# A change to a kernel

A Trainium2 kernel in Tile for eight cores. Each change is traced through the code before it is run; then its result is given, and at the end why.

## The inputs

From the reference program:

~~~python
D_MODEL = 1024
BATCH = 1
SEQ = 1024
DEPTH = 1
CHUNK = 64
D_MIX = D_MODEL
D_CONV = D_MIX // 2
CONV_GROUPS = 8
CONV_WIDTH = 31
HEAD_DIM = 64
N_HEADS = (D_MIX - D_CONV) // HEAD_DIM
N_KV = 2
GROUP = N_HEADS // N_KV
WINDOW = 128
WINDOW_CHUNKS = WINDOW // CHUNK
IN_COLS = 2 * D_CONV + N_HEADS * HEAD_DIM + 2 * N_KV * HEAD_DIM
N_EXPERTS = 32
TOP_K = 4
D_FF = D_MODEL
SWIGLU_LIMIT = 7.0
SWIGLU_ALPHA = 1.702
EXPERT_BLOCK = 128
EPS = 1e-5
kernel_name = "hybrid_conformer_swa_sink_moe_block"
_drawn_inputs = setup_float32
def setup_float32(seed: int = 0) -> dict:
    key = jax.random.key(0)
    ks = jax.random.split(key, 20)
    f32 = jnp.float32
    nrm = lambda k, shape, s: jax.random.normal(k, shape, f32) * s
    return {
        "x": nrm(ks[0], (BATCH, SEQ, D_MODEL), 1.0),
        "norm1_g": 1.0 + nrm(ks[1], (D_MODEL,), 0.02),
        "w_in": nrm(ks[2], (D_MODEL, IN_COLS), D_MODEL ** -0.5),
        "conv_w": nrm(ks[3], (CONV_WIDTH, D_CONV), CONV_WIDTH ** -0.5),
        "conv_b": nrm(ks[4], (D_CONV,), 0.02),
        "conv_ln_g": 1.0 + nrm(ks[5], (D_CONV,), 0.02),
        "conv_ln_b": nrm(ks[6], (D_CONV,), 0.02),
        "q_norm_g": 1.0 + nrm(ks[7], (HEAD_DIM,), 0.02),
        "k_norm_g": 1.0 + nrm(ks[8], (HEAD_DIM,), 0.02),
        "sinks": nrm(ks[9], (N_HEADS,), 1.0),
        "w_out": nrm(ks[10], (D_MIX, D_MODEL), D_MIX ** -0.5),
        "norm2_g": 1.0 + nrm(ks[11], (D_MODEL,), 0.02),
        "router_w": nrm(ks[12], (D_MODEL, N_EXPERTS), D_MODEL ** -0.5),
        "router_b": nrm(ks[13], (N_EXPERTS,), 0.01),
        "w1": nrm(ks[14], (N_EXPERTS, D_MODEL, 2 * D_FF), D_MODEL ** -0.5),
        "b1": nrm(ks[15], (N_EXPERTS, 2 * D_FF), 0.02),
        "w2": nrm(ks[16], (N_EXPERTS, D_FF, D_MODEL), D_FF ** -0.5),
        "b2": nrm(ks[17], (N_EXPERTS, D_MODEL), 0.02),
    }
def setup_float32(seed=0):
    import zlib
    import numpy as np
    out = dict(_drawn_inputs(seed))
    spreads = {}
    factors = {'q_norm_g': 6.055, 'k_norm_g': 3.577, 'sinks': 4.121, 'b1': 5.498, 'b2': 6.289}
    for name, (base, spread) in spreads.items():
        noise = np.random.default_rng([zlib.crc32(name.encode()), seed]).standard_normal(out[name].shape)
        drawn = base * np.exp(spread * noise) if base else spread * noise
        out[name] = __import__('jax').numpy.asarray(drawn.astype(out[name].dtype))
    for name, factor in factors.items():
        out[name] = (out[name] * factor).astype(out[name].dtype)
    return out
def setup_inputs():
    return {k: jnp.asarray(v).astype(jnp.bfloat16) for k, v in setup_float32(0).items()}
~~~

## The kernel

This version passes the check below.

~~~python
import numpy as np
import ml_dtypes
import concourse.bass as bass
from concourse import mybir
from concourse.kernels.custom_comms.mesh import (
    tile_mesh_allgather_device,
    tile_mesh_einops_device,
)
BF = mybir.dt.bfloat16
F32 = mybir.dt.float32
U32 = mybir.dt.uint32
AF = mybir.ActivationFunctionType
OP = mybir.AluOpType
AX = mybir.AxisListType
ALL = ("core_a", "core_b", "hbm")
GROUPS = [list(range(8))]
EPS = 1e-5
W = 32
NE = 4
def input_shard_spec():
    return {
        "w1": (ALL, None, None),
        "b1": (ALL, None),
        "w2": (ALL, None, None),
    }
def kernel(tc, ins, outs):
    nc = tc.nc
    out = outs[0]
    PS = bass.MemoryType.PSUM
    V, S, P, T, G = nc.vector, nc.scalar, nc.sync, nc.tensor, nc.gpsimd
    bfc = np.zeros((128, 128 + 128 + 32 + 128), np.float32)
    bfc[:, 0:128] = np.eye(128)
    bfc[:, 128:256] = np.triu(np.ones((128, 128)), 1)
    bfc[:, 256:288] = np.arange(32)[None, :]
    bfc[:, 288:416] = 1.0
    c_bf = nc.inline_tensor(bfc.astype(ml_dtypes.bfloat16), name="c_bf")
    fl = np.ones((8, 64, 1), np.float32)
    fl[0] = 0.0
    c_fl = nc.inline_tensor(fl, name="c_fl")
    mk = np.zeros((8, 128), np.float32)
    mk[0, 0:64] = -1e30
    c_mk = nc.inline_tensor(mk.astype(ml_dtypes.bfloat16), name="c_mk")
    pid = nc.sync.partition_id()
    from contextlib import ExitStack
    with ExitStack() as es:
        big = es.enter_context(tc.tile_pool(name="big", bufs=1))
        wk = es.enter_context(tc.tile_pool(name="wk", bufs=1))
        tmp = es.enter_context(tc.tile_pool(name="tmp", bufs=2))
        pa = es.enter_context(tc.tile_pool(name="pa", bufs=5, space=PS))
        pcp = es.enter_context(tc.tile_pool(name="pcp", bufs=1, space=PS))
        pt = es.enter_context(tc.tile_pool(name="pt", bufs=2, space=PS))
        def bank():
            return pa.tile([128, 512], F32, name="bank")
        def tbank():
            return pt.tile([128, 1024], BF, name="tbank")
        K48 = 49152
        R1 = K48 + 32768
        F = 2 * K48
        M = 3 * K48 + 32768
        xb = big.tile([128, 1024], BF, name="xb", offset=M)
        xa = big.tile([128, 1024], BF, name="xa", offset=F + 30720)
        P.dma_start(out=xb[:], in_=ins["x"][0, bass.ds(pid * 128, 128), :])
        hoff = (pid * 128 + 960) % 1024
        P.dma_start(out=xa[0:64, :], in_=ins["x"][0, bass.ds(hoff, 64), :])
        P.dma_start(out=xa[64:128, :], in_=ins["x"][0, bass.ds(pid * 128, 64), :])
        cb = wk.tile([128, 416], BF, name="cb")
        S.dma_start(out=cb[:], in_=c_bf[:])
        ident, tri, iota, ones = cb[:, 0:128], cb[:, 128:256], cb[:, 256:288], cb[:, 288:416]
        rowsA = wk.tile([82, 128], BF, name="rowsA")
        rowsB = wk.tile([124, 128], BF, name="rowsB")
        V.memset(rowsA[:], 0.0)
        S.dma_start(out=rowsB[:], in_=ins["conv_w"][:, :].flatten().rearrange("(r c) -> r c", c=128))
        S.dma_start(out=rowsA[0:8, :], in_=ins["norm1_g"][:].rearrange("(r c) -> r c", c=128))
        G.dma_start(out=rowsA[80:81, 0:64], in_=ins["q_norm_g"][:].rearrange("(r c) -> r c", r=1))
        G.dma_start(out=rowsA[81:82, 0:64], in_=ins["k_norm_g"][:].rearrange("(r c) -> r c", r=1))
        G.dma_start(out=rowsA[8:16, :], in_=ins["norm2_g"][:].rearrange("(r c) -> r c", c=128))
        G.dma_start(out=rowsA[16:80, :], in_=ins["b1"][:, :].flatten().rearrange("(r c) -> r c", c=128))
        w_qkv = big.tile([128, 8, 768], BF, name="w_qkv", offset=F)
        w_cv = big.tile([128, 8, 1024], BF, name="w_cv", offset=F + 12288)
        w_o = big.tile([128, 8, 1024], BF, name="w_o", offset=F + 32768)
        win = ins["w_in"].rearrange("(k p) f -> p k f", p=128)
        P.dma_start(out=w_qkv[:, 0:4, :], in_=win[:, 0:4, 1024:1792])
        P.dma_start(out=w_qkv[:, 4:8, :], in_=win[:, 4:8, 1024:1792])
        flag = wk.tile([64, 1], F32, name="flag")
        mrow = wk.tile([1, 128], BF, name="mrow")
        P.dma_start(out=flag[:], in_=c_fl[bass.ds(pid, 1), :, :].rearrange("o p f -> (o p) f"))
        P.dma_start(out=mrow[:], in_=c_mk[bass.ds(pid, 1), :])
        P.dma_start(out=w_cv[:, 0:4, :], in_=win[:, 0:4, 0:1024])
        P.dma_start(out=w_cv[:, 4:8, :], in_=win[:, 4:8, 0:1024])
        sinkr = wk.tile([128, 4], BF, name="sinkr")
        sk = ins["sinks"][:].rearrange("(a b) -> b a", b=2)
        with nc.allow_non_contiguous_dma(reason="tiny"):
            G.dma_start(out=sinkr[0:64, :], in_=sk[0:1, :].partition_broadcast(64))
            G.dma_start(out=sinkr[64:128, :], in_=sk[1:2, :].partition_broadcast(64))
        cvb = wk.tile([1, 512], BF, name="cvb")
        G.dma_start(out=cvb[:], in_=ins["conv_b"][:].rearrange("(r c) -> r c", r=1))
        lngb = big.tile([128, 2, 512], BF, name="lngb", offset=M + 14336)
        G.dma_start(out=lngb[:, 0, :], in_=ins["conv_ln_g"][:].rearrange("(r c) -> r c", r=1).partition_broadcast(128))
        G.dma_start(out=lngb[:, 1, :], in_=ins["conv_ln_b"][:].rearrange("(r c) -> r c", r=1).partition_broadcast(128))
        rwt = wk.tile([128, 8, 32], BF, name="rwt")
        G.dma_start(out=rwt[:], in_=ins["router_w"].rearrange("(k p) f -> p k f", p=128))
        rbt = wk.tile([128, 32], BF, name="rbt")
        G.dma_start(out=rbt[:], in_=ins["router_b"][:].rearrange("(r c) -> r c", r=1).partition_broadcast(128))
        b2t = big.tile([32, 1024], BF, name="b2t", offset=M + 16384)
        G.dma_start(out=b2t[:], in_=ins["b2"][:, :])
        P.dma_start(out=w_o[:], in_=ins["w_out"].rearrange("(k p) f -> p k f", p=128))
        w1t, w2t = [], []
        for e in range(NE):
            base = (e % 3) * K48
            a = big.tile([128, 8, 2048], BF, name=f"w1_{e}", offset=base)
            b = big.tile([128, 8, 1024], BF, name=f"w2_{e}", offset=base + 32768)
            w1t.append(a)
            w2t.append(b)
        def load_w1(e):
            src1 = ins["w1"][e].rearrange("(k p) f -> p k f", p=128)
            for k in range(8):
                P.dma_start(out=w1t[e][:, k, :], in_=src1[:, k, :])
        def load_w2(e):
            src2 = ins["w2"][e].rearrange("(k p) f -> p k f", p=128)
            for k in range(4):
                P.dma_start(out=w2t[e][:, 2 * k:2 * k + 2, :], in_=src2[:, 2 * k:2 * k + 2, :])
        load_w1(0)
        load_w2(0)
        load_w1(1)
        nhalf = wk.tile([128, 16], F32, name="nhalf")
        V.memset(nhalf[:], -0.5)
        onesf = wk.tile([128, 128], F32, name="onesf")
        V.memset(onesf[:], 1.0)
        identf = wk.tile([128, 128], F32, name="identf")
        V.tensor_copy(identf[:], ident)
        def mean_square(src, name):
            junk = big.tile([128, 1024], BF, name="junk", offset=F + 28672)
            ss = wk.tile([128, 1], F32, name="ss_" + name)
            S.activation(out=junk[:], in_=src, func=AF.Square, accum_out=ss[:])
            V.tensor_scalar(out=ss[:], in0=ss[:], scalar1=1.0 / 1024, scalar2=EPS, op0=OP.mult, op1=OP.add)
            r = wk.tile([128, 1], F32, name="r_" + name)
            G.tensor_tensor(out=r[:], in0=ss[:], in1=nhalf[:, 0:1], op=OP.pow)
            return ss, r
        vA = wk.tile([128, 82], F32, name="vA")
        vB = wk.tile([128, 124], BF, name="vB")
        tb = tbank()
        T.transpose(tb[:, 0:8], rowsA[0:8, :], ident[0:8, 0:8])
        g1m = wk.tile([128, 8], F32, name="g1m")
        V.tensor_scalar(out=g1m[:], in0=tb[:, 0:8], scalar1=-1.0, scalar2=None, op0=OP.add)
        uh = big.tile([128, 8, 192], BF, name="uh", offset=R1)
        ul = big.tile([128, 8, 192], BF, name="ul", offset=R1 + 3072)
        uc = big.tile([128, 8, 160], BF, name="uc", offset=R1 + 6144)
        tb = tbank()
        for k in range(8):
            T.transpose(tb[:, k * 128:(k + 1) * 128], xb[:, k * 128:(k + 1) * 128], ident)
        t3 = tb[:].rearrange("p (k c) -> p k c", k=8)
        S.activation(out=uh[:, :, 64:192], in_=t3, func=AF.Copy)
        V.tensor_tensor(out=ul[:, :, 64:192], in0=uh[:, :, 64:192], in1=g1m[:].unsqueeze(2).to_broadcast([128, 8, 128]), op=OP.mult)
        tb = tbank()
        for k in range(8):
            T.transpose(tb[:, k * 64:(k + 1) * 64], xa[0:64, k * 128:(k + 1) * 128], ident[0:64, 0:64])
        t3 = tb[:, 0:512].rearrange("p (k c) -> p k c", k=8)
        S.activation(out=uh[:, :, 0:64], in_=t3, func=AF.Copy)
        V.tensor_tensor(out=ul[:, :, 0:64], in0=uh[:, :, 0:64], in1=g1m[:].unsqueeze(2).to_broadcast([128, 8, 64]), op=OP.mult)
        V.tensor_tensor(out=uc[:], in0=uh[:, :, 32:192], in1=ul[:, :, 32:192], op=OP.add)
        msb, rb = mean_square(xb[:], "xb")
        msa, ra = mean_square(xa[:], "xa")
        psq, pskB, pskA = bank(), bank(), bank()
        for i, u in enumerate((uh, ul)):
            for k in range(8):
                f = dict(start=(i == 0 and k == 0), stop=(i == 1 and k == 7))
                T.matmul(pskB[:, 0:256], lhsT=u[:, k, 64:192], rhs=w_qkv[:, k, 512:768], **f)
                T.matmul(psq[:, 0:512], lhsT=u[:, k, 64:192], rhs=w_qkv[:, k, 0:512], **f)
                T.matmul(pskA[:, 0:256], lhsT=u[:, k, 0:128], rhs=w_qkv[:, k, 512:768], **f)
        ssq = wk.tile([128, 12], F32, name="ssq")
        sq = big.tile([128, 512], F32, name="sq", offset=M + 12288)
        sq2 = big.tile([128, 256], F32, name="sq2", offset=R1 + 15104)
        S.activation(out=sq2[:, 0:128], in_=pskA[:, 0:128], func=AF.Square)
        S.activation(out=sq2[:, 128:256], in_=pskB[:, 0:128], func=AF.Square)
        V.tensor_reduce(out=ssq[:, 8:12], in_=sq2[:].rearrange("p (h d) -> p h d", d=64), axis=AX.X, op=OP.add)
        S.activation(out=sq[:], in_=psq[:, 0:512], func=AF.Square)
        V.tensor_reduce(out=ssq[:, 0:8], in_=sq[:].rearrange("p (h d) -> p h d", d=64), axis=AX.X, op=OP.add)
        e2 = wk.tile([128, 2], F32, name="e2")
        V.tensor_scalar(out=e2[:, 0:1], in0=msa[:], scalar1=EPS, scalar2=None, op0=OP.mult)
        V.tensor_scalar(out=e2[:, 1:2], in0=msb[:], scalar1=EPS, scalar2=None, op0=OP.mult)
        rq = wk.tile([128, 12], F32, name="rq")
        V.tensor_scalar(out=ssq[:, 8:10], in0=ssq[:, 8:10], scalar1=1.0 / 64, scalar2=e2[:, 0:1], op0=OP.mult, op1=OP.add)
        V.tensor_scalar(out=ssq[:, 10:12], in0=ssq[:, 10:12], scalar1=1.0 / 64, scalar2=e2[:, 1:2], op0=OP.mult, op1=OP.add)
        V.tensor_scalar(out=ssq[:, 0:8], in0=ssq[:, 0:8], scalar1=1.0 / 64, scalar2=e2[:, 1:2], op0=OP.mult, op1=OP.add)
        G.tensor_tensor(out=rq[:, 8:12], in0=ssq[:, 8:12], in1=nhalf[:, 0:4], op=OP.pow)
        G.tensor_tensor(out=rq[:, 0:8], in0=ssq[:, 0:8], in1=nhalf[:, 0:8], op=OP.pow)
        qn = big.tile([128, 8, 64], F32, name="qn", offset=R1 + 9984)
        kn = big.tile([128, 2, 2, 64], F32, name="kn", offset=R1 + 12032)
        for i, ps in enumerate((pskA, pskB)):
            V.tensor_tensor(out=kn[:, i], in0=ps[:, 0:128].rearrange("p (h d) -> p h d", d=64),
                            in1=rq[:, 8 + 2 * i:10 + 2 * i].unsqueeze(2).to_broadcast([128, 2, 64]), op=OP.mult)
        V.tensor_tensor(out=qn[:], in0=psq[:, 0:512].rearrange("p (h d) -> p h d", d=64),
                        in1=rq[:, 0:8].unsqueeze(2).to_broadcast([128, 8, 64]), op=OP.mult)
        vv = []
        for i, (ps, r) in enumerate(((pskA, ra), (pskB, rb))):
            t = wk.tile([128, 2, 2, 64], BF, name=f"v{i}")
            S.activation(out=t[:], in_=ps[:, 128:256].rearrange("p (g d) -> p g d", g=2).unsqueeze(2).to_broadcast([128, 2, 2, 64]),
                         func=AF.Copy, scale=r[:])
            vv.append(t)
        tb = tbank()
        T.transpose(tb[:, 0:82], rowsA[:], ident[0:82, 0:82])
        T.transpose(tb[:, 128:252], rowsB[:], ident[0:124, 0:124])
        V.tensor_copy(vB[:], tb[:, 128:252])
        V.tensor_copy(vA[:], tb[:, 0:82])
        g2T = vA[:, 8:16]
        gqk = wk.tile([64, 1], F32, name="gqk")
        V.tensor_scalar(out=gqk[:], in0=vA[0:64, 80:81], scalar1=vA[0:64, 81:82], scalar2=0.125, op0=OP.mult, op1=OP.mult)
        sinkf = wk.tile([128, 4], F32, name="sinkf")
        V.tensor_copy(sinkf[:], sinkr[:])
        kT = big.tile([64, 2, 2, 128], F32, name="kT", offset=R1 + 4096)
        qT = big.tile([64, 2, 8, 64], F32, name="qT", offset=R1)
        tk = bank()
        for i in range(4):
            T.transpose(tk[0:64, i * 128:(i + 1) * 128], kn[:, i // 2, i % 2, :], identf[:])
        V.tensor_scalar(out=kT[:].rearrange("p a g c -> p (a g c)"), in0=tk[0:64, 0:512], scalar1=gqk[:], scalar2=None, op0=OP.mult)
        for hh in range(2):
            tq = bank()
            for h in range(4):
                T.transpose(tq[0:64, h * 128:(h + 1) * 128], qn[:, hh * 4 + h, :], identf[:])
            S.activation(out=qT[:, :, hh * 4:(hh + 1) * 4, :].rearrange("p c h t -> p h c t"),
                         in_=tq[0:64, :].rearrange("p (h c t) -> p h c t", h=4, c=2), func=AF.Copy)
        dgb = wk.tile([128, 128], F32, name="dgb")
        dga = wk.tile([64, 64], F32, name="dga")
        V.tensor_scalar(out=dgb[:], in0=identf[:], scalar1=rb[:], scalar2=0.5, op0=OP.mult, op1=OP.mult)
        V.tensor_scalar(out=dga[:], in0=identf[0:64, 0:64], scalar1=ra[0:64, :], scalar2=0.5, op0=OP.mult, op1=OP.mult)
        V.tensor_scalar(out=dga[:], in0=dga[:], scalar1=flag[:], scalar2=None, op0=OP.mult)
        pb = bank()
        T.matmul(pb[:, 32:160], lhsT=onesf[:], rhs=dgb[:], start=True, stop=True)
        T.matmul(pb[:, 0:32], lhsT=onesf[0:64, :], rhs=dga[:, 32:64], start=True, stop=True)
        rbh = wk.tile([128, 160], F32, name="rbh")
        S.activation(out=rbh[:], in_=pb[:, 0:160], func=AF.Copy)
        z = big.tile([128, 4, 160], BF, name="z", offset=R1 + 8704)
        for cp in range(2):
            pv, pg = bank(), bank()
            for part, ps in enumerate((pv, pg)):
                for c2 in range(2):
                    col = part * 512 + (cp * 2 + c2) * 128
                    for k in range(8):
                        T.matmul(ps[:, c2 * 160:(c2 + 1) * 160], lhsT=w_cv[:, k, col:col + 128], rhs=uc[:, k, :],
                                 start=(k == 0), stop=(k == 7))
            gs = big.tile([128, 2, 160], F32, name=f"gs{cp}", offset=F + 9216 + 1280 * cp)
            rb2 = rbh[:].unsqueeze(1).to_broadcast([128, 2, 160])
            V.tensor_tensor(out=gs[:], in0=pg[:, 0:320].rearrange("p (c t) -> p c t", c=2), in1=rb2, op=OP.mult)
            S.activation(out=gs[:], in_=gs[:], func=AF.Tanh)
            V.scalar_tensor_tensor(out=gs[:], in0=gs[:], scalar=1.0, in1=rb2, op0=OP.add, op1=OP.mult)
            V.tensor_tensor(out=z[:, cp * 2:cp * 2 + 2, :], in0=gs[:], in1=pv[:, 0:320].rearrange("p (c t) -> p c t", c=2), op=OP.mult)
        mx = wk.tile([128, 2, 4], F32, name="mx")
        nmx = wk.tile([128, 2, 4], F32, name="nmx")
        den = wk.tile([128, 2, 4], F32, name="den")
        esk = wk.tile([128, 2, 4], F32, name="esk")
        ex = big.tile([128, 2, 4, 128], BF, name="ex", offset=R1 + 13056)
        pn = big.tile([128, 2, 4, 128], BF, name="pn", offset=R1 + 6144)
        pT = big.tile([128, 2, 4, 128], BF, name="pT", offset=R1 + 9984)
        mixT = big.tile([128, 8, 128], BF, name="mixT", offset=M + 2048)
        scs = [bank(), bank()]
        for c in range(2):
            sc = scs[c]
            for hp in range(4):
                o = sc[:, hp * 128:(hp + 1) * 128]
                T.matmul(o, lhsT=qT[:, c, 2 * hp:2 * hp + 2, :], rhs=kT[:, c, hp // 2, :], start=True, stop=(c == 1))
                if c == 0:
                    T.matmul(o, lhsT=ones[0:1, :], rhs=mrow[:], start=False, stop=True)
            V.tensor_reduce(out=mx[:, c, :], in_=sc[:].rearrange("p (h c) -> p h c", h=4), axis=AX.X, op=OP.max)
            V.tensor_tensor(out=mx[:, c, :], in0=mx[:, c, :], in1=sinkf[:], op=OP.max)
            V.tensor_scalar(out=nmx[:, c, :], in0=mx[:, c, :], scalar1=-1.0, scalar2=None, op0=OP.mult)
            for hp in range(4):
                S.activation(out=ex[:, c, hp, :], in_=sc[:, hp * 128:(hp + 1) * 128], func=AF.Exp,
                             bias=nmx[:, c, hp:hp + 1], accum_out=den[:, c, hp:hp + 1])
            V.tensor_tensor(out=esk[:, c, :], in0=nmx[:, c, :], in1=sinkf[:], op=OP.add)
            S.activation(out=esk[:, c, :], in_=esk[:, c, :], func=AF.Exp)
            V.tensor_tensor(out=den[:, c, :], in0=den[:, c, :], in1=esk[:, c, :], op=OP.add)
            V.reciprocal(out=den[:, c, :], in_=den[:, c, :])
            V.tensor_tensor(out=pn[:, c], in0=ex[:, c], in1=den[:, c, :].unsqueeze(2).to_broadcast([128, 4, 128]), op=OP.mult)
            tb = tbank()
            for hp in range(4):
                T.transpose(tb[:, hp * 128:(hp + 1) * 128], pn[:, c, hp, :], ident)
            S.activation(out=pT[:, c].rearrange("p a b -> p (a b)"), in_=tb[:, 0:512], func=AF.Copy)
            ov = bank()
            for hp in range(4):
                T.matmul(ov[:, hp * 128:(hp + 1) * 128], lhsT=vv[c][:, hp // 2, :, :], rhs=pT[:, c, hp, :], start=True, stop=True)
            for h2 in range(2):
                V.tensor_copy(mixT[h2 * 64:(h2 + 1) * 64, 4:8, c * 64:(c + 1) * 64],
                              ov[h2 * 64:(h2 + 1) * 64, :].rearrange("p (h a t) -> p h a t", h=4, a=2)[:, :, h2, :])
        diag = big.tile([128, 4, 31, 128], BF, name="diag", offset=3 * K48)
        vB3 = vB[:].rearrange("p (t c) -> p c t", c=4)
        for ct in range(4):
            for t0 in range(0, 31, 4):
                tn = min(4, 31 - t0)
                eng = V if ct == 0 or (ct == 1 and t0 < 16) else G
                eng.tensor_tensor(
                    out=diag[:, ct, t0:t0 + tn, :],
                    in0=ident.unsqueeze(1).to_broadcast([128, tn, 128]),
                    in1=vB3[:, ct, t0:t0 + tn].unsqueeze(2).to_broadcast([128, tn, 128]),
                    op=OP.mult,
                )
        pc = pcp.tile([128, 512], F32, name="pc")
        T.matmul(pc[:], lhsT=ones[0:1, :], rhs=cvb[:], start=True, stop=False)
        for ct in range(4):
            for tap in range(31):
                T.matmul(pc[:, ct * 128:(ct + 1) * 128], lhsT=z[:, ct, 2 + tap:130 + tap], rhs=diag[:, ct, tap, :],
                         start=False, stop=(ct == 3 and tap == 30))
        st = wk.tile([128, 6], F32, name="st")
        V.bn_stats(out=st[:], in_=pc[:])
        mv = wk.tile([128, 2], F32, name="mv")
        V.bn_aggr(out=mv[:], in_=st[:])
        rl = wk.tile([128, 1], F32, name="rl")
        V.tensor_scalar(out=rl[:], in0=mv[:, 1:2], scalar1=EPS, scalar2=None, op0=OP.add)
        G.tensor_tensor(out=rl[:], in0=rl[:], in1=nhalf[:, 0:1], op=OP.pow)
        y1 = big.tile([128, 512], F32, name="y1", offset=F)
        th = big.tile([128, 512], F32, name="th", offset=F + 2048)
        zs = big.tile([128, 512], BF, name="zs", offset=F + 4096)
        V.scalar_tensor_tensor(out=y1[:], in0=pc[:], scalar=mv[:, 0:1], in1=lngb[:, 0, :], op0=OP.subtract, op1=OP.mult)
        V.scalar_tensor_tensor(out=y1[:], in0=y1[:], scalar=rl[:], in1=lngb[:, 1, :], op0=OP.mult, op1=OP.add)
        S.activation(out=th[:], in_=y1[:], func=AF.Tanh, scale=0.5)
        V.scalar_tensor_tensor(out=zs[:], in0=th[:], scalar=1.0, in1=y1[:], op0=OP.add, op1=OP.mult)
        tb = tbank()
        for ct in range(4):
            T.transpose(tb[:, ct * 128:(ct + 1) * 128], zs[:, ct * 128:(ct + 1) * 128], ident)
        S.activation(out=mixT[:, 0:4, :].rearrange("p a b -> p (a b)"), in_=tb[:, 0:512], func=AF.Copy, scale=0.5)
        load_w2(1)
        h = big.tile([128, 1024], F32, name="h", offset=M + 4096)
        ph = [bank(), bank()]
        for i, k in enumerate([4, 5, 6, 7, 0, 1, 2, 3]):
            for n in range(2):
                T.matmul(ph[n][:], lhsT=mixT[:, k, :], rhs=w_o[:, k, n * 512:(n + 1) * 512], start=(i == 0), stop=(i == 7))
        for n in range(2):
            V.tensor_tensor(out=h[:, n * 512:(n + 1) * 512], in0=ph[n][:], in1=xb[:, n * 512:(n + 1) * 512], op=OP.add)
        rwf = wk.tile([128, 8, 32], F32, name="rwf")
        V.tensor_tensor(out=rwf[:], in0=rwt[:], in1=g2T.unsqueeze(2).to_broadcast([128, 8, 32]), op=OP.mult)
        hT = big.tile([128, 8, 128], F32, name="hT", offset=F + 5120)
        for n in range(2):
            ps = bank()
            for k in range(4):
                T.transpose(ps[:, k * 128:(k + 1) * 128], h[:, (n * 4 + k) * 128:(n * 4 + k + 1) * 128], identf[:])
            dst = hT[:, n * 4:(n + 1) * 4, :].rearrange("p a b -> p (a b)")
            if n == 0:
                S.activation(out=dst, in_=ps[:], func=AF.Copy)
            else:
                V.tensor_copy(dst, ps[:])
        ms2, r2 = mean_square(h[:], "h")
        pl = bank()
        for k in range(8):
            T.matmul(pl[:, 0:32], lhsT=hT[:, k, :], rhs=rwf[:, k, :], start=(k == 0), stop=(k == 7))
        vn = big.tile([128, 1024], BF, name="vn", offset=M + 8192)
        lg = wk.tile([128, 32], F32, name="lg")
        V.scalar_tensor_tensor(out=lg[:], in0=pl[:, 0:32], scalar=r2[:], in1=rbt[:], op0=OP.mult, op1=OP.add)
        m8 = wk.tile([128, 8], F32, name="m8")
        V.max(out=m8[:], in_=lg[:])
        i8 = wk.tile([128, 8], U32, name="i8")
        V.max_index(out=i8[:], in_max=m8[:], in_values=lg[:])
        i8f = wk.tile([128, 8], F32, name="i8f")
        V.tensor_copy(i8f[:], i8[:])
        oh = wk.tile([128, 32, 4], F32, name="oh")
        V.tensor_tensor(out=oh[:], in0=iota.unsqueeze(2).to_broadcast([128, 32, 4]),
                        in1=i8f[:, 0:4].unsqueeze(1).to_broadcast([128, 32, 4]), op=OP.is_equal)
        msk = wk.tile([128, 32], F32, name="msk")
        V.tensor_reduce(out=msk[:], in_=oh[:], axis=AX.X, op=OP.add)
        mskb = wk.tile([128, 32], BF, name="mskb")
        V.tensor_copy(mskb[:], msk[:])
        pr = bank()
        T.matmul(pr[:, 0:32], lhsT=tri, rhs=mskb[:], start=True, stop=True)
        rk = wk.tile([128, 32], F32, name="rk")
        V.tensor_scalar(out=rk[:], in0=msk[:], scalar1=-1000.0, scalar2=1000.0, op0=OP.mult, op1=OP.add)
        V.tensor_tensor(out=rk[:], in0=rk[:], in1=pr[:, 0:32], op=OP.add)
        sel = big.tile([128, 32, W], BF, name="sel", offset=M + 10240)
        V.tensor_tensor(out=sel[:], in0=iota.unsqueeze(1).to_broadcast([128, 32, W]),
                        in1=rk[:].unsqueeze(2).to_broadcast([128, 32, W]), op=OP.is_equal)
        S.activation(out=vn[:], in_=h[:], func=AF.Copy, scale=r2[:])
        recvs = []
        for kh in range(2):
            send = big.tile([128, 8, 4, 128], BF, name=f"send{kh}", offset=3 * K48 + 8192 * kh)
            recv = big.tile([128, 8, 4, 128], BF, name=f"recv{kh}", offset=3 * K48 + 16384 + 8192 * kh)
            recvs.append(recv)
            for kk in range(4):
                k = kh * 4 + kk
                for n in range(2):
                    ps = bank()
                    T.matmul(ps[:], lhsT=vn[:, k * 128:(k + 1) * 128], rhs=sel[:, n * 16:(n + 1) * 16, :], start=True, stop=True)
                    dst = send[:, n * 4:(n + 1) * 4, kk, :]
                    src = ps[:].rearrange("p (s c) -> p s c", s=4)
                    if n == 0:
                        V.tensor_scalar(out=dst, in0=src, scalar1=g2T[:, k:k + 1], scalar2=None, op0=OP.mult)
                    else:
                        S.activation(out=dst, in_=src, func=AF.Copy, scale=g2T[:, k:k + 1])
            tile_mesh_einops_device(tc, recv[:].rearrange("p s k c -> p s (k c)"),
                                    send[:].rearrange("p s k c -> p (s k c)"),
                                    rearrange="R p (S c) -> S p R c", replica_groups=GROUPS)
        ge = wk.tile([128, 32], F32, name="ge")
        nm = wk.tile([128, 1], F32, name="nm")
        V.tensor_scalar(out=nm[:], in0=m8[:, 0:1], scalar1=-1.0, scalar2=None, op0=OP.mult)
        S.activation(out=ge[:], in_=lg[:], func=AF.Exp, bias=nm[:])
        load_w1(2)
        load_w2(2)
        gm = wk.tile([128, 32], F32, name="gm")
        gs = wk.tile([128, 1], F32, name="gsum")
        V.scalar_tensor_tensor(out=gm[:], in0=ge[:], scalar=1.0, in1=msk[:], op0=OP.mult, op1=OP.mult, accum_out=gs[:])
        V.reciprocal(out=gs[:], in_=gs[:])
        gt = wk.tile([128, 32], BF, name="gt")
        V.tensor_scalar(out=gt[:], in0=gm[:], scalar1=gs[:], scalar2=None, op0=OP.mult)
        cT = big.tile([128, 8, 8, 16], BF, name="cT", offset=M + 2048)
        sel4 = sel[:].rearrange("p (R e) (h r) -> p h e R r", e=4, h=2)
        gth3 = gt[:].rearrange("p (R e) -> p e R", e=4)
        for hh in range(2):
            V.tensor_tensor(out=cT[:, hh * 4:(hh + 1) * 4, :, :], in0=sel4[:, hh],
                            in1=gth3.unsqueeze(3).to_broadcast([128, 4, 8, 16]), op=OP.mult)
        cmb = big.tile([128, 8, 128], BF, name="cmb", offset=M)
        tb = tbank()
        for f in range(8):
            T.transpose(tb[:, f * 128:(f + 1) * 128], cT[:, f, :, :].rearrange("p a b -> p (a b)"), ident)
        V.tensor_copy(cmb[:].rearrange("p a b -> p (a b)"), tb[:])
        gT = wk.tile([32, 128], BF, name="gT")
        tb = tbank()
        T.transpose(tb[0:32, 0:128], gt[:], ident)
        V.tensor_copy(gT[:], tb[0:32, 0:128])
        b1l = wk.tile([128, 64], F32, name="b1l")
        V.tensor_scalar(out=b1l[:], in0=vA[:, 16:80], scalar1=1.0, scalar2=None, op0=OP.add)
        ysend = [big.tile([128, 8, 512], BF, name=f"ysend{n}", offset=3 * K48 + 8192 * n) for n in range(2)]
        for e in range(NE):
            act = big.tile([128, 8, 2, 8, 16], BF, name="act", offset=M + 12288)
            for j in range(8):
                ps = bank()
                for part in range(2):
                    col = part * 1024 + j * 128
                    for k in range(8):
                        T.matmul(ps[:, part * 256:(part + 1) * 256], lhsT=w1t[e][:, k, col:col + 128],
                                 rhs=recvs[k // 4][:, :, k % 4, e * 32:(e + 1) * 32], start=(k == 0), stop=(k == 7))
                bc = 16 + e * 16 + j
                xl = tmp.tile([128, 256], BF, name="xl")
                S.activation(out=xl[:], in_=ps[:, 256:512], func=AF.Identity, bias=b1l[:, e * 16 + 8 + j:e * 16 + 9 + j])
                xg = tmp.tile([128, 256], BF, name="xg")
                V.tensor_scalar(out=xg[:], in0=ps[:, 0:256], scalar1=vA[:, bc:bc + 1], scalar2=7.0, op0=OP.add, op1=OP.min)
                sg = tmp.tile([128, 256], BF, name="sg")
                S.activation(out=sg[:], in_=xg[:], func=AF.Sigmoid, scale=1.702)
                V.tensor_scalar(out=xl[:], in0=xl[:], scalar1=8.0, scalar2=-6.0, op0=OP.min, op1=OP.max)
                V.tensor_tensor(out=xl[:], in0=xl[:], in1=xg[:], op=OP.mult)
                V.tensor_tensor(out=act[:, j].rearrange("p h s r -> p s h r"), in0=sg[:].rearrange("p (s h r) -> p s h r", s=8, h=2),
                                in1=xl[:].rearrange("p (s h r) -> p s h r", s=8, h=2), op=OP.mult)
            if e == 0:
                load_w1(3)
                load_w2(3)
            for n in range(2):
                for hh in range(2):
                    ps = bank()
                    for j in range(8):
                        T.matmul(ps[:], lhsT=act[:, j, hh, :, :], rhs=w2t[e][:, j, n * 512:(n + 1) * 512],
                                 start=(j == 0), stop=(j == 7))
                    dst = ysend[n][:, hh * 4 + e, :]
                    if hh == 0:
                        V.tensor_copy(dst, ps[:])
                    else:
                        S.activation(out=dst, in_=ps[:], func=AF.Copy)
        outv = out[0].rearrange("(r p) f -> p r f", p=128)
        yr, ob, every = [], [], []
        for n in range(2):
            yr.append(big.tile([128, 8, 512], BF, name=f"yr{n}", offset=K48 + 8192 * n))
            tile_mesh_einops_device(tc, yr[n][:], ysend[n][:], rearrange="R (S r) f c -> S (R r) f c", replica_groups=GROUPS)
        for n in range(2):
            ob = big.tile([128, 512], BF, name=f"ob{n}", offset=3 * K48 + 16384 + 1024 * n)
            ps = bank()
            T.matmul(ps[:], lhsT=gT[:], rhs=b2t[:, n * 512:(n + 1) * 512], start=True, stop=False)
            for f in range(8):
                T.matmul(ps[:], lhsT=cmb[:, f, :], rhs=yr[n][:, f, :], start=False, stop=(f == 7))
            V.tensor_tensor(out=ob[:], in0=ps[:], in1=h[:, n * 512:(n + 1) * 512], op=OP.add)
            every = big.tile([128, 8, 512], BF, name=f"every{n}", offset=K48 + 16384 + 8192 * n)
            tile_mesh_allgather_device(tc, every[:], ob[:], "R p f -> S p R f", replica_groups=GROUPS)
            P.dma_start(out=outv[:, :, n * 512:(n + 1) * 512], in_=every[:])
~~~

## The check

Each version is built for the chip and then run in the instruction-level simulator with its race detector on. The run must end, and the outputs must be finite and agree with the reference within bounds. A version can fail by a data race, a semaphore race, a deadlock, NaN or inf, wrong values, a read of memory that it has not written, or a refusal by the build. The simulator fills memory that was never written with NaN and refuses most reads of bytes that still belong to an earlier tile. Tile gives a tile its slot at its first write; tiles of one tag take their slots in the order in which the code first writes them, while other ready work may be reordered; a deadlock over slots is found when the kernel is built.

## Change 1, to the kernel above

~~~diff
--- before.py
+++ after.py
@@ -9,6 +9,8 @@
 BF = mybir.dt.bfloat16
 F32 = mybir.dt.float32
 U32 = mybir.dt.uint32
+I32 = mybir.dt.int32
+ET = mybir.EngineType
 AF = mybir.ActivationFunctionType
 OP = mybir.AluOpType
 AX = mybir.AxisListType
@@ -41,11 +43,11 @@
     mk[0, 0:64] = -1e30
     c_mk = nc.inline_tensor(mk.astype(ml_dtypes.bfloat16), name="c_mk")
     pid = nc.sync.partition_id()
+    pidv = nc.vector.partition_id()
     from contextlib import ExitStack
     with ExitStack() as es:
         big = es.enter_context(tc.tile_pool(name="big", bufs=1))
         wk = es.enter_context(tc.tile_pool(name="wk", bufs=1))
-        tmp = es.enter_context(tc.tile_pool(name="tmp", bufs=2))
         pa = es.enter_context(tc.tile_pool(name="pa", bufs=5, space=PS))
         pcp = es.enter_context(tc.tile_pool(name="pcp", bufs=1, space=PS))
         pt = es.enter_context(tc.tile_pool(name="pt", bufs=2, space=PS))
@@ -113,7 +115,7 @@
             w2t.append(b)
         def load_w1(e):
             src1 = ins["w1"][e].rearrange("(k p) f -> p k f", p=128)
-            for k in range(8):
+            for k in (3, 4, 5, 6, 0, 1, 2, 7) if e == 2 else range(8):
                 P.dma_start(out=w1t[e][:, k, :], in_=src1[:, k, :])
         def load_w2(e):
             src2 = ins["w2"][e].rearrange("(k p) f -> p k f", p=128)
@@ -124,7 +126,7 @@
         load_w1(1)
         nhalf = wk.tile([128, 16], F32, name="nhalf")
         V.memset(nhalf[:], -0.5)
-        onesf = wk.tile([128, 128], F32, name="onesf")
+        onesf = big.tile([128, 128], F32, name="onesf", offset=3 * K48 + 32256)
         V.memset(onesf[:], 1.0)
         identf = wk.tile([128, 128], F32, name="identf")
         V.tensor_copy(identf[:], ident)
@@ -219,7 +221,7 @@
                 T.transpose(tq[0:64, h * 128:(h + 1) * 128], qn[:, hh * 4 + h, :], identf[:])
             S.activation(out=qT[:, :, hh * 4:(hh + 1) * 4, :].rearrange("p c h t -> p h c t"),
                          in_=tq[0:64, :].rearrange("p (h c t) -> p h c t", h=4, c=2), func=AF.Copy)
-        dgb = wk.tile([128, 128], F32, name="dgb")
+        dgb = big.tile([128, 128], F32, name="dgb", offset=F + 11776)
         dga = wk.tile([64, 64], F32, name="dga")
         V.tensor_scalar(out=dgb[:], in0=identf[:], scalar1=rb[:], scalar2=0.5, op0=OP.mult, op1=OP.mult)
         V.tensor_scalar(out=dga[:], in0=identf[0:64, 0:64], scalar1=ra[0:64, :], scalar2=0.5, op0=OP.mult, op1=OP.mult)
@@ -325,7 +327,7 @@
                 T.matmul(ph[n][:], lhsT=mixT[:, k, :], rhs=w_o[:, k, n * 512:(n + 1) * 512], start=(i == 0), stop=(i == 7))
         for n in range(2):
             V.tensor_tensor(out=h[:, n * 512:(n + 1) * 512], in0=ph[n][:], in1=xb[:, n * 512:(n + 1) * 512], op=OP.add)
-        rwf = wk.tile([128, 8, 32], F32, name="rwf")
+        rwf = big.tile([128, 8, 32], F32, name="rwf", offset=F + 9216)
         V.tensor_tensor(out=rwf[:], in0=rwt[:], in1=g2T.unsqueeze(2).to_broadcast([128, 8, 32]), op=OP.mult)
         hT = big.tile([128, 8, 128], F32, name="hT", offset=F + 5120)
         for n in range(2):
@@ -350,7 +352,7 @@
         V.max_index(out=i8[:], in_max=m8[:], in_values=lg[:])
         i8f = wk.tile([128, 8], F32, name="i8f")
         V.tensor_copy(i8f[:], i8[:])
-        oh = wk.tile([128, 32, 4], F32, name="oh")
+        oh = big.tile([128, 32, 4], F32, name="oh", offset=3 * K48 + 31744)
         V.tensor_tensor(out=oh[:], in0=iota.unsqueeze(2).to_broadcast([128, 32, 4]),
                         in1=i8f[:, 0:4].unsqueeze(1).to_broadcast([128, 32, 4]), op=OP.is_equal)
         msk = wk.tile([128, 32], F32, name="msk")
@@ -366,10 +368,16 @@
         V.tensor_tensor(out=sel[:], in0=iota.unsqueeze(1).to_broadcast([128, 32, W]),
                         in1=rk[:].unsqueeze(2).to_broadcast([128, 32, W]), op=OP.is_equal)
         S.activation(out=vn[:], in_=h[:], func=AF.Copy, scale=r2[:])
+        pcn = bank()
+        T.matmul(pcn[:, 0:32], lhsT=ones, rhs=mskb[:], start=True, stop=True)
+        cntm = wk.tile([128, 32], BF, name="cntm")
+        V.tensor_copy(cntm[:], pcn[:, 0:32])
+        cnta = wk.tile([128, 8, 32], BF, name="cnta")
+        tile_mesh_allgather_device(tc, cnta[:], cntm[:], "R p f -> S p R f", replica_groups=GROUPS)
         recvs = []
         for kh in range(2):
-            send = big.tile([128, 8, 4, 128], BF, name=f"send{kh}", offset=3 * K48 + 8192 * kh)
-            recv = big.tile([128, 8, 4, 128], BF, name=f"recv{kh}", offset=3 * K48 + 16384 + 8192 * kh)
+            send = big.tile([128, 8, 4, 128], BF, name=f"send{kh}", offset=F + 12288 + 8192 * kh)
+            recv = big.tile([128, 8, 4, 128], BF, name=f"recv{kh}", offset=3 * K48 + 8192 * kh)
             recvs.append(recv)
             for kk in range(4):
                 k = kh * 4 + kk
@@ -385,6 +393,20 @@
             tile_mesh_einops_device(tc, recv[:].rearrange("p s k c -> p s (k c)"),
                                     send[:].rearrange("p s k c -> p (s k c)"),
                                     rearrange="R p (S c) -> S p R c", replica_groups=GROUPS)
+        c4 = wk.tile([1, 8, 4], F32, name="c4")
+        pr0 = wk.tile([1, 12, 4], F32, name="pr0")
+        pr1 = wk.tile([1, 12, 4], F32, name="pr1")
+        V.memset(pr0[:], 0.0)
+        V.memset(pr1[:], 0.0)
+        V.tensor_scalar(out=c4[:], in0=cnta[0:1, :, bass.ds(pidv * 4, 4)], scalar1=float(W), scalar2=None, op0=OP.min)
+        V.tensor_copy(pr0[:, 5:12, :], c4[:, 0:7, :])
+        V.tensor_tensor(out=pr1[:, 4:12, :], in0=pr0[:, 4:12, :], in1=pr0[:, 3:11, :], op=OP.add)
+        V.tensor_tensor(out=pr0[:, 4:12, :], in0=pr1[:, 4:12, :], in1=pr1[:, 2:10, :], op=OP.add)
+        V.tensor_tensor(out=pr1[:, 4:12, :], in0=pr0[:, 4:12, :], in1=pr0[:, 0:8, :], op=OP.add)
+        oi = wk.tile([1, 9, 4], I32, name="oi")
+        V.tensor_copy(oi[:, 0:8, :], pr1[:, 4:12, :])
+        V.tensor_tensor(out=pr0[:, 0:1, :], in0=pr1[:, 11:12, :], in1=c4[:, 7:8, :], op=OP.add)
+        V.tensor_scalar(out=oi[:, 8:9, :], in0=pr0[:, 0:1, :], scalar1=16.0, scalar2=None, op0=OP.max)
         ge = wk.tile([128, 32], F32, name="ge")
         nm = wk.tile([128, 1], F32, name="nm")
         V.tensor_scalar(out=nm[:], in0=m8[:, 0:1], scalar1=-1.0, scalar2=None, op0=OP.mult)
@@ -414,41 +436,78 @@
         V.tensor_copy(gT[:], tb[0:32, 0:128])
         b1l = wk.tile([128, 64], F32, name="b1l")
         V.tensor_scalar(out=b1l[:], in0=vA[:, 16:80], scalar1=1.0, scalar2=None, op0=OP.add)
-        ysend = [big.tile([128, 8, 512], BF, name=f"ysend{n}", offset=3 * K48 + 8192 * n) for n in range(2)]
+        ysend = []
+        xc = big.tile([128, 8, NE, 256], BF, name="xc", offset=3 * K48 + 16384)
+        actc = big.tile([128, 8, 256], BF, name="actc", offset=M + 8192)
+        actw = big.tile([128, 8, 2, 8, 16], BF, name="actw", offset=M + 12288)
+        G.memset(xc[:], 0.0)
+        G.memset(actc[:], 0.0)
+        xls, xgs, sgs = [], [], []
+        for lst, nme in ((xls, "xl"), (xgs, "xg"), (sgs, "sg")):
+            for i in range(2):
+                t = wk.tile([128, 256], BF, name=f"{nme}{i}")
+                G.memset(t[:], 0.0)
+                lst.append(t)
+        bounds = dict(min_val=0, max_val=256 - W, skip_runtime_bounds_check_because="sums of at most 7 counts clamped to 32")
+        nb = dict(min_val=16, max_val=256, skip_runtime_bounds_check_because="sum of 8 counts clamped to 32")
+        def compact(e):
+            _, offs = nc.values_load_multi_w_load_instructions(oi[0:1, 0:8, e], engines=[ET.DVE], **bounds)
+            for s in range(8):
+                for kh in range(2):
+                    V.tensor_copy(xc[:, kh * 4:(kh + 1) * 4, e, bass.ds(offs[s], W)], recvs[kh][:, s, :, e * W:(e + 1) * W])
+            return offs
+        def spread(offs, jh):
+            for s in range(8):
+                V.tensor_copy(actw[:, jh * 4:(jh + 1) * 4, :, s, :],
+                              actc[:, jh * 4:(jh + 1) * 4, bass.ds(offs[s], W)].rearrange("p j (h r) -> p j h r", h=2))
+        offs = {0: compact(0)}
         for e in range(NE):
-            act = big.tile([128, 8, 2, 8, 16], BF, name="act", offset=M + 12288)
+            sr = {}
+            for eng, et in ((T, ET.PE), (S, ET.Activation), (V, ET.DVE)):
+                _, (nv,) = nc.values_load_multi_w_load_instructions(oi[0:1, 8:9, e], engines=[et], **nb)
+                eng.move_shape([eng.shape_register(0)], [[(1, nv)]])
+                sr[et] = eng.shape_register(0)
+            def dyn(ap, et):
+                return ap.shape_from_register(sr[et])
+            PEt, At, Vt = ET.PE, ET.Activation, ET.DVE
             for j in range(8):
                 ps = bank()
                 for part in range(2):
                     col = part * 1024 + j * 128
                     for k in range(8):
-                        T.matmul(ps[:, part * 256:(part + 1) * 256], lhsT=w1t[e][:, k, col:col + 128],
-                                 rhs=recvs[k // 4][:, :, k % 4, e * 32:(e + 1) * 32], start=(k == 0), stop=(k == 7))
+                        T.matmul(dyn(ps[:, part * 256:(part + 1) * 256], PEt), lhsT=w1t[e][:, k, col:col + 128],
+                                 rhs=dyn(xc[:, k, e, :], PEt), start=(k == 0), stop=(k == 7))
                 bc = 16 + e * 16 + j
-                xl = tmp.tile([128, 256], BF, name="xl")
-                S.activation(out=xl[:], in_=ps[:, 256:512], func=AF.Identity, bias=b1l[:, e * 16 + 8 + j:e * 16 + 9 + j])
-                xg = tmp.tile([128, 256], BF, name="xg")
-                V.tensor_scalar(out=xg[:], in0=ps[:, 0:256], scalar1=vA[:, bc:bc + 1], scalar2=7.0, op0=OP.add, op1=OP.min)
-                sg = tmp.tile([128, 256], BF, name="sg")
+                xl, xg, sg = xls[j % 2], xgs[j % 2], sgs[j % 2]
+                S.activation(out=dyn(xl[:], At), in_=dyn(ps[:, 256:512], At), func=AF.Identity, bias=b1l[:, e * 16 + 8 + j:e * 16 + 9 + j])
+                V.tensor_scalar(out=dyn(xg[:], Vt), in0=dyn(ps[:, 0:256], Vt), scalar1=vA[:, bc:bc + 1], scalar2=7.0, op0=OP.add, op1=OP.min)
                 S.activation(out=sg[:], in_=xg[:], func=AF.Sigmoid, scale=1.702)
                 V.tensor_scalar(out=xl[:], in0=xl[:], scalar1=8.0, scalar2=-6.0, op0=OP.min, op1=OP.max)
                 V.tensor_tensor(out=xl[:], in0=xl[:], in1=xg[:], op=OP.mult)
-                V.tensor_tensor(out=act[:, j].rearrange("p h s r -> p s h r"), in0=sg[:].rearrange("p (s h r) -> p s h r", s=8, h=2),
-                                in1=xl[:].rearrange("p (s h r) -> p s h r", s=8, h=2), op=OP.mult)
+                V.tensor_tensor(out=actc[:, j, :], in0=sg[:], in1=xl[:], op=OP.mult)
+                if j == 4:
+                    spread(offs[e], 0)
+                if e == 0 and j in (1, 3, 6):
+                    offs[(1, 3, 6).index(j) + 1] = compact((1, 3, 6).index(j) + 1)
+            spread(offs[e], 1)
             if e == 0:
                 load_w1(3)
                 load_w2(3)
+                ysend = [big.tile([128, 8, 512], BF, name=f"ysend{n}", offset=3 * K48 + 8192 * n) for n in range(2)]
+            wb = [bank() for _ in range(4)]
+            for jh in range(2):
+                for n in range(2):
+                    for hh in range(2):
+                        for j in range(jh * 4, jh * 4 + 4):
+                            T.matmul(wb[n * 2 + hh][:], lhsT=actw[:, j, hh, :, :], rhs=w2t[e][:, j, n * 512:(n + 1) * 512],
+                                     start=(j == 0), stop=(j == 7))
             for n in range(2):
                 for hh in range(2):
-                    ps = bank()
-                    for j in range(8):
-                        T.matmul(ps[:], lhsT=act[:, j, hh, :, :], rhs=w2t[e][:, j, n * 512:(n + 1) * 512],
-                                 start=(j == 0), stop=(j == 7))
                     dst = ysend[n][:, hh * 4 + e, :]
                     if hh == 0:
-                        V.tensor_copy(dst, ps[:])
+                        V.tensor_copy(dst, wb[n * 2 + hh][:])
                     else:
-                        S.activation(out=dst, in_=ps[:], func=AF.Copy)
+                        S.activation(out=dst, in_=wb[n * 2 + hh][:], func=AF.Copy)
         outv = out[0].rearrange("(r p) f -> p r f", p=128)
         yr, ob, every = [], [], []
         for n in range(2):
~~~

### Trace

1. The diff, hunk by hunk.
- Adds `I32`, `ET` and `pidv`; drops the pool `tmp`.
- `load_w1(2)` takes k in the order 3,4,5,6,0,1,2,7.
- `onesf`, `dgb`, `rwf` and `oh` leave `wk` for fixed offsets in `big`.
- Adds `pcn` (tag `bank`), `cntm`, `cnta` and an allgather of counts.
- `send` moves to F+12288 and `recv` to 3*K48.
- Adds `c4`, `pr0`, `pr1` and `oi`: a prefix sum.
- Adds `xc`, `actc`, `actw`, six persistent `xl/xg/sg` tiles, `compact`, `spread`, shape registers and four `wb` banks. `ysend` is created inside e == 0.

2. Byte map, with K48=49152, F=98304, M=180224 and 3*K48=147456. `diag` holds 4*31*128*2 = 31744 bytes, so it ends at 3*K48+31744. `oh` (512 bytes) fills 31744..32256 and `onesf` (512) fills 32256..32768, which is M. Neither touches `diag`. `dgb` covers F+11776..12288: below it `gs1` ends at F+10496+1280 = F+11776, and above it `w_cv` begins at F+12288. It lies over `w_qkv`, whose last reader is the q/k/v matmul loop, earlier in the code. `rwf` covers F+9216..10240, above `hT` (ends F+9216) and over `gs0`, whose last read is the write of `z`. These reuses are tile overlaps, which Tile orders through releases.

3. Does the moved exchange trample a live tile? `send0/1` cover F+12288..28672, exactly the old `w_cv`, read last by the `pv/pg` matmuls. `junk` starts at F+28672. `recv0/1` cover 3*K48..+16384 over `diag`, which the convolution has finished with; the old `recv` also stood on `diag`. Peer readiness belongs to the helper, whose lines are left out. `load_w1(2)` puts k=3..6 at F+12288..28672, over `send`, and is coded after both exchanges. The tuple names all eight k once.

4. Later overlaps. `xc` is 8*4*256*2 = 16384 bytes, 3*K48+16384..M, over `diag`, `oh` and `onesf`, all read out before `G.memset(xc[:], 0.0)`. `actc` (4096 bytes) is M+8192..12288, over `vn` (2048) and `sel` (2048). The last readers are the send matmuls and the `cT` products, both coded before its memset. `actw` takes the old place of `act`. `ysend` lies over `recv`; the readers of `recv` are the four `compact` calls, the last at e=0, j=6, before the first write of `ysend`. `ob` lies over `xc`, after its last matmul. No cycle appears among these, since in each the predecessor's last reader precedes its successor in the code.

5. Counts. `lhsT=ones`, `rhs=mskb` gives every partition the column sum of a 0/1 mask over 128 tokens, at most 128 and exact in bf16. The allgather has the form that `every` uses: [128,32] into [128,8,32]. `bass.ds(pidv * 4, 4)` selects this core's experts; sharding gives core p experts 4p..4p+3, and send slot `n * 4` onward follows the same order.

6. Is the prefix sum off by one? After the memsets, `pr0[5:12]` = c0..c6, so index 4+s holds c(s-1) and index 4 holds 0. Shift 1 into `pr1[4:12]`, shift 2 into `pr0[4:12]` (reading `pr1[2:10]`, with 2..3 zero), shift 4 into `pr1[4:12]` (reading `pr0[0:8]`, with 0..3 zero). Index 11 ends as c0+...+c6 and index 4 as 0. Outputs and inputs always differ in tile. `oi[8]` = index 11 + c7, at least 16. With all counts 32: offsets 0..224, total 256, matching the stated bounds.

7. `compact`, s=0, 3, 7. Source s writes 32 columns at `offs[s]`, with its tokens first and zeros after (ranks beyond the count select nothing). Source 1 then starts at c0 and covers the zeros. The order is the Vector program order, with writes to one tile tracked. For s=7 the end is at most 224+32=256. Columns past the last are zero from a copy or the memset. Source shape [128,4,32] equals destination shape. An odd offset is an odd multiple of two bytes; the Trainium skill's SBUF page allows bf16 at any two-byte multiple.

8. Does a partial width leave NaN? Matmuls write nv columns, and both PSUM readers take `dyn(...)` with nv from the same `oi[8]`. The static ops then read all 256 columns of `xl`, `xg`, `sg`; each was zeroed by `G.memset`. Stale tails: `xl` is clamped to [-6,8] before multiplying by an `xg` that is finite, so it cannot grow without limit. Nothing unwritten is read.

9. `spread` for s=7 takes 32 columns from `offs[7]`. Columns past a source's count carry another source's rows or tails: finite. The combine weight `cT` is built from `sel`, zero for unused slots, so they contribute nothing. All eight s and both jh cover `actw`. `spread(offs[e], 0)` follows j=4, after j=0..3 were written. The next expert's `actc[:, 0]` write follows both spreads.

10. PSUM: five `bank` slots. The four `wb` take slots after the `ps` tiles, whose readers depend on nothing in `wb`. One slot remains for the next expert's j=0, and evacuation frees the rest. The four interleaved groups sit in four banks, so no start flag clears another group, per the Trainium skill's PSUM page. Within `ps`, part 0 closes before part 1 starts, and part 1 only overwrites other columns.

11. Does `shape_register(0)` get rewritten for e+1 before expert e's instructions use it? `move_shape` is coded after expert e's uses on each engine; whether Tile records that register as a dependence is not printed. Were it not, `oi` would be ready early and a hoist possible. Likewise up to 32 offsets are held on the Vector engine at e=0, j=6, plus nv and addresses; the Trainium skill does not state the register count. Both stay open on unseen lines.

12. Space: `wk` loses 512+512+1024+512 and `tmp` 3072 bytes; it gains six 512-byte tiles, `cnta` 512, `cntm` 64 and about 660 for the scan tiles. The total falls.

13. Weighing: data placement, scan, compaction and tails all close. The riskiest new access is the matmul over `dyn(xc[:, k, e, :], PEt)` with its readers; it closes by the same nv on three engines and by the memsets. What remains is the register handling and the register budget, not shown to fail. The forecast is a pass, with moderate confidence.

Verdict before the run: it passes the check (chance of passing: 68 in 100).

### Result

The version passed the check.

## Why change 1 passed

A near version read memory that it had not written, or went out of bounds:

~~~text
concourse.bass_interp.WorkerFailure: Worker process crashed during simulation: 1 (exit code 1), 2 (exit code 1), 3 (exit code 1), 4 (exit code 1), 5 (exit code 1), 6 (exit code 1), 7 (exit code 1), 8 (exit code 1)
Worker 1 raised RuntimeError: Attempt to read data for psum tensor bank_936 (id: 49) accessed memory that's potentially conflicting with
- bank_821 (line 56, id: 44)
(The other workers' errors are in this exception's `raised`, and on stderr.)
~~~

From that version to this one (the hunks that bear on the fault; one other is left out):

~~~diff
--- before.py
+++ after.py
@@ -444,4 +443,10 @@
         G.memset(xc[:], 0.0)
         G.memset(actc[:], 0.0)
+        xls, xgs, sgs = [], [], []
+        for lst, nme in ((xls, "xl"), (xgs, "xg"), (sgs, "sg")):
+            for i in range(2):
+                t = wk.tile([128, 256], BF, name=f"{nme}{i}")
+                G.memset(t[:], 0.0)
+                lst.append(t)
         bounds = dict(min_val=0, max_val=256 - W, skip_runtime_bounds_check_because="sums of at most 7 counts clamped to 32")
         nb = dict(min_val=16, max_val=256, skip_runtime_bounds_check_because="sum of 8 counts clamped to 32")
@@ -459,5 +464,5 @@
         for e in range(NE):
             sr = {}
-            for eng, et in ((T, ET.PE),):
+            for eng, et in ((T, ET.PE), (S, ET.Activation), (V, ET.DVE)):
                 _, (nv,) = nc.values_load_multi_w_load_instructions(oi[0:1, 8:9, e], engines=[et], **nb)
                 eng.move_shape([eng.shape_register(0)], [[(1, nv)]])
@@ -474,9 +479,7 @@
                                  rhs=dyn(xc[:, k, e, :], PEt), start=(k == 0), stop=(k == 7))
                 bc = 16 + e * 16 + j
-                xl = tmp.tile([128, 256], BF, name="xl")
-                S.activation(out=xl[:], in_=ps[:, 256:512], func=AF.Identity, bias=b1l[:, e * 16 + 8 + j:e * 16 + 9 + j])
-                xg = tmp.tile([128, 256], BF, name="xg")
-                V.tensor_scalar(out=xg[:], in0=ps[:, 0:256], scalar1=vA[:, bc:bc + 1], scalar2=7.0, op0=OP.add, op1=OP.min)
-                sg = tmp.tile([128, 256], BF, name="sg")
+                xl, xg, sg = xls[j % 2], xgs[j % 2], sgs[j % 2]
+                S.activation(out=dyn(xl[:], At), in_=dyn(ps[:, 256:512], At), func=AF.Identity, bias=b1l[:, e * 16 + 8 + j:e * 16 + 9 + j])
+                V.tensor_scalar(out=dyn(xg[:], Vt), in0=dyn(ps[:, 0:256], Vt), scalar1=vA[:, bc:bc + 1], scalar2=7.0, op0=OP.add, op1=OP.min)
                 S.activation(out=sg[:], in_=xg[:], func=AF.Sigmoid, scale=1.702)
                 V.tensor_scalar(out=xl[:], in0=xl[:], scalar1=8.0, scalar2=-6.0, op0=OP.min, op1=OP.max)
~~~

The easiest place to break is the pair of PSUM reads behind the variable-width matmuls. The matmul writes only `dyn(ps[:, part * 256:(part + 1) * 256], PEt)`, that is nv columns, with nv loaded from `oi[0:1, 8:9, e]` and at least 16. The passing version reads `dyn(ps[:, 256:512], At)` and `dyn(ps[:, 0:256], Vt)`, and its loop `for eng, et in ((T, ET.PE), (S, ET.Activation), (V, ET.DVE))` loads the same `oi` entry into a shape register on each reading engine. Written and read widths therefore agree.

The near version loaded the register for `T` alone and read `ps[:, 256:512]` and `ps[:, 0:256]` whole. Where nv is below 256, the columns past nv still belong to the bank slot's earlier tile. The message says that: a read of `bank_936` met memory potentially conflicting with `bank_821`. The message does not name the instruction, but of the printed lines that differ only these two, an `S.activation` and a `V.tensor_scalar`, read PSUM. The rule is the check's refusal of bytes that belong to an earlier tile.

Narrow reads leave the tails of `xl` and `xg` unwritten by this pass, while `in_=xg[:]` and the Vector operations still take 256 columns. The `G.memset(t[:], 0.0)` on the persistent `xl` and `xg` tiles supplies those bytes the first time; later passes find finite values left there. `sg` is written whole before it is read.

The trace in hindsight. Step 8 decided it: it matched the readers' nv to the matmul's, which is where the near version fails, and found the memset tails that the narrow reads then need.

The count of 32 offsets in step 11 is right: at e=0, j=6 expert 0's eight are still needed by `spread(offs[e], 1)` after the loop. Its "plus nv" is doubtful, since no line after `move_shape` uses nv.

The pass settles the doubts of step 11 for the checker: the build found registers enough, and no hoisted `move_shape` showed. Steps 3 and 11 rested on left-out lines, the exchange helper and Tile's handling of the shape register. Chip behaviour: not run.

To carry over. When a matmul's output width becomes a runtime value, check that each PSUM reader takes its width from the same value, and that every later full-width read of the evacuated tile finds its tail already written.
